# A change to a kernel

A Trainium2 kernel in Tile. Each change is traced through the code before it is run; then its result is given, and at the end why.

## The inputs

From the reference program:

~~~python
D_MODEL = 1024
BATCH = 1
SEQ = 2048
DEPTH = 1
DEC_BATCH = 1
DEC_SEQ = 256
PAST_LEN = 128
D_PLE = 256
CHUNK = 64
N_DIR = 2
EPS = 1e-6
GLA_HEADS = 4
GLA_KEY = D_MODEL // 2
GLA_VAL = D_MODEL
GLA_DK = GLA_KEY // GLA_HEADS
GLA_DV = GLA_VAL // GLA_HEADS
GLA_RANK = 16
GLA_TAU = 16.0
SSD_WIDTH = D_MODEL
SSD_HEADDIM = 64
SSD_HEADS = SSD_WIDTH // SSD_HEADDIM
SSD_GROUPS = 4
SSD_HPG = SSD_HEADS // SSD_GROUPS
SSD_STATE = 128
SSD_CONV = 5
SSD_XBC = SSD_WIDTH + 2 * SSD_GROUPS * SSD_STATE
MIX_WIDTH = GLA_VAL + SSD_WIDTH
SPLIT_SIZES = (GLA_KEY, GLA_KEY, GLA_VAL, GLA_VAL, N_DIR * GLA_RANK,
               SSD_WIDTH, SSD_XBC, N_DIR * SSD_HEADS)
IN_WIDTH = (2 * GLA_KEY + 2 * GLA_VAL + N_DIR * GLA_RANK
            + SSD_WIDTH + SSD_XBC + N_DIR * SSD_HEADS)
kernel_name = "hybrid_gla_ssd_parallel_encoder"
_drawn_inputs = setup_inputs
def setup_inputs(seed: int = 0) -> dict:
    key = jax.random.key(seed)
    ks = jax.random.split(key, 24)
    nrm = jax.random.normal
    f32 = jnp.float32
    dt0 = jnp.exp(jax.random.uniform(ks[12], (DEPTH, N_DIR, SSD_HEADS), f32,
                                     float(np.log(1e-3)), float(np.log(1e-1))))
    return {
        "x_prompt": nrm(ks[0], (BATCH, SEQ, D_MODEL), f32),
        "x_sample": nrm(ks[1], (DEC_BATCH, DEC_SEQ, D_MODEL), f32),
        "p_prompt": nrm(ks[2], (DEPTH, BATCH, SEQ, D_PLE), f32),
        "p_sample": nrm(ks[3], (DEPTH, DEC_BATCH, DEC_SEQ, D_PLE), f32),
        "norm_g": 1.0 + 0.02 * nrm(ks[4], (DEPTH, D_MODEL), f32),
        "w_in": nrm(ks[5], (DEPTH, D_MODEL, IN_WIDTH), f32) * D_MODEL ** -0.5,
        "w_gla_gate": nrm(ks[6], (DEPTH, N_DIR, GLA_RANK, GLA_KEY), f32) * GLA_RANK ** -0.5,
        "b_gla_gate": 0.1 * nrm(ks[7], (DEPTH, N_DIR, GLA_KEY), f32),
        "gla_onorm_g": 1.0 + 0.02 * nrm(ks[8], (DEPTH, GLA_DV), f32),
        "conv_w": nrm(ks[9], (DEPTH, SSD_CONV, SSD_XBC), f32) * SSD_CONV ** -0.5,
        "conv_b": 0.02 * nrm(ks[10], (DEPTH, SSD_XBC), f32),
        "dt_bias": dt0 + jnp.log(-jnp.expm1(-dt0)),
        "a_log": jnp.log(jax.random.uniform(ks[11], (DEPTH, N_DIR, SSD_HEADS), f32, 1.0, 16.0)),
        "d_skip": 1.0 + 0.1 * nrm(ks[13], (DEPTH, SSD_HEADS), f32),
        "ssd_norm_g": 1.0 + 0.02 * nrm(ks[14], (DEPTH, SSD_WIDTH), f32),
        "w_out": nrm(ks[15], (DEPTH, MIX_WIDTH, D_MODEL), f32) * MIX_WIDTH ** -0.5,
        "w_ple_gate": nrm(ks[16], (DEPTH, D_MODEL, D_MODEL), f32) * D_MODEL ** -0.5,
        "w_ple_proj": nrm(ks[17], (DEPTH, D_PLE, D_MODEL), f32) * D_PLE ** -0.5,
        "ple_norm_g": 1.0 + 0.02 * nrm(ks[18], (DEPTH, D_MODEL), f32),
        "final_norm_g": 1.0 + 0.02 * nrm(ks[19], (D_MODEL,), f32),
    }
def setup_inputs(seed=0):
    import zlib
    import numpy as np
    out = dict(_drawn_inputs(seed))
    spreads = {}
    factors = {'norm_g': 2.942,
     'b_gla_gate': 4.23,
     'gla_onorm_g': 23.759,
     'conv_b': 20.976,
     'ssd_norm_g': 42.888,
     'ple_norm_g': 200.0,
     'final_norm_g': 22.763,
     'd_skip': 63.655}
    for name, (base, spread) in spreads.items():
        noise = np.random.default_rng([zlib.crc32(name.encode()), seed]).standard_normal(out[name].shape)
        drawn = base * np.exp(spread * noise) if base else spread * noise
        out[name] = __import__('jax').numpy.asarray(drawn.astype(out[name].dtype))
    for name, factor in factors.items():
        out[name] = (out[name] * factor).astype(out[name].dtype)
    return out
~~~

## The kernel

This version passes the check below. Parts that the changes do not touch are left out, as marked.

~~~python
import math
from contextlib import ExitStack
import concourse.bass as bass
import concourse.tile as tile
from concourse import mybir
from concourse._compat import with_exitstack
F32 = mybir.dt.float32
F32R = mybir.dt.float32r
AF = mybir.ActivationFunctionType
ALU = mybir.AluOpType
PSUM = bass.MemoryType.PSUM
DRAM = bass.MemoryType.DRAM
P = 128
T = 256
C = 128
NBP, NBS = 8, 1
NB = NBP + NBS
NT = NB * T
KT = 8
NH = 4
EPS = 1e-6
TAU = 16.0
QS = 128 ** -0.5
CLAMP = -70.0 * TAU
@with_exitstack
def hybrid(ctx, tc, xT, pT, wsec, wsmall, wlast, wproj, wgate, bgate, norm_g, gla_g,
           conv_w, conv_b, dt_bias, a_log, d_skip, ssd_g, ple_g, fin_g, out):
    nc = tc.nc
    ve, sc, po, te, sy = nc.vector, nc.scalar, nc.gpsimd, nc.tensor, nc.sync
    const = ctx.enter_context(tc.tile_pool(name="const", bufs=1))
    dram = ctx.enter_context(tc.tile_pool(name="scratch", bufs=1, space=DRAM))
    wpool = ctx.enter_context(tc.tile_pool(name="wpool", bufs=1))
    upool = ctx.enter_context(tc.tile_pool(name="upool", bufs=1))
    pp = ctx.enter_context(tc.tile_pool(name="pp", bufs=1, space=PSUM))
    def bank(tag, shape, name):
        return pp.tile(shape, F32, name=name, tag=tag, bufs=3 if tag == "pj" else 5)
    uD = [dram.tile([P, KT, T], F32, name=f"uD{b}") for b in range(NB)]
    cumD = [dram.tile([P, NH, 2, T], F32, name=f"cumD{b}") for b in range(NB)]
    fbD = [dram.tile([32, T], F32, name=f"fbD{b}") for b in range(NB)]
    ebD = [dram.tile([32, T], F32, name=f"ebD{b}") for b in range(NB)]
    mixD = [[dram.tile([P, 2, T], F32, name=f"mixD{b}_{s}") for s in range(8)] for b in range(NB)]
    ssD = [[dram.tile([1, T], F32, name=f"ssD{b}_{s}") for s in range(8)] for b in range(NB)]
    zD = [dram.tile([P, 2, T], F32, name=f"zD{b}") for b in range(NB)]
    UD = [[dram.tile([P, 2, T], F32, name=f"UD{b}_{q}") for q in range(2)] for b in range(NB)]
    hD = [dram.tile([P, KT, T], F32, name=f"hD{b}") for b in range(NB)]
    h1D = [dram.tile([P, KT, T], F32, name=f"h1D{b}") for b in range(NB)]
    ident = const.tile([P, P], F32, name="ident")
    po.memset(ident, 0.0)
    po.affine_select(out=ident, in_=ident, compare_op=ALU.not_equal, fill=1.0, base=0,
                     pattern=[[-1, P]], channel_multiplier=1)
    ones = const.tile([P, P], F32, name="ones")
    ve.memset(ones, 1.0)
    mask = const.tile([P, 2, C], F32, name="mask")
    po.memset(mask, 0.0)
    po.affine_select(out=mask[:, 0, :], in_=mask[:, 0, :], compare_op=ALU.is_gt, fill=1.0, base=0,
                     pattern=[[-1, C]], channel_multiplier=1)
    po.affine_select(out=mask[:, 1, :], in_=mask[:, 1, :], compare_op=ALU.is_ge, fill=1.0, base=0,
                     pattern=[[1, C]], channel_multiplier=-1)
    floor = const.tile([P, C], F32, name="floor")
    ve.memset(floor, CLAMP)
    zero32 = const.tile([32, C], F32, name="zero32")
    ve.memset(zero32, 0.0)
    eps = const.tile([P, 1], F32, name="eps")
    ve.memset(eps, EPS)
    eps4 = const.tile([P, 1], F32, name="eps4")
    ve.memset(eps4, 4.0 * EPS)
    def vec(name, src, shape, scale=None):
        t = const.tile(shape, F32, name=name)
        sy.dma_start(t, src)
        if scale is not None:
            ve.tensor_scalar(t, t, scale, None, ALU.mult)
        return t
    g_in = vec("g_in", norm_g, [P, KT])
    g_gla = vec("g_gla", gla_g, [P, 2], 0.5)
    g_ssd = vec("g_ssd", ssd_g, [P, KT])
    g_ple = vec("g_ple", ple_g, [P, KT], 0.5)
    g_fin = vec("g_fin", fin_g, [P, KT])
    cw = vec("cw", conv_w, [P, 16, 5], 0.5)
    cb = vec("cb", conv_b, [P, 16], 0.5)
    bg = vec("bg", bgate, [P, 2, NH])
    dsk = vec("dsk", d_skip, [P, KT])
    dtb = vec("dtb", dt_bias, [32, 1])
    alog = vec("alog", a_log, [32, 1])
    aneg = const.tile([32, 1], F32, name="aneg")
    sc.activation(aneg, alog, AF.Exp)
    ve.tensor_scalar(aneg, aneg, -1.0, None, ALU.mult)
    dirm = const.tile([32, 2], F32, name="dirm")
    po.memset(dirm, 1.0)
# ... lines 89 to 92 left out
    tm = const.tile([P, 2 * NB, 96], F32, name="tm")
    def split(raw, hi, lo, lo_eng):
        sc.activation(hi, raw, AF.Copy)
        lo_eng.tensor_tensor(lo, raw, hi.bitcast(F32), ALU.subtract)
    def walloc(tag, shape, name, bufs, dt):
        return wpool.tile(shape, dt, name=name, tag=tag, bufs=bufs)
    def load_w(src, tag, alloc=None):
        halves = []
        for kh in range(2):
            raw = upool.tile([P, 4, T], F32, name=f"wr_{tag}_{kh}", tag="uraw", bufs=2)
            sy.dma_start(raw, src[kh])
            hi, lo = ((alloc or walloc)(f"w{q}", [P, 4, T], f"w{q}_{tag}_{kh}", 8, F32R) for q in ("h", "l"))
            split(raw, hi, lo, ve)
            halves.append((hi, lo))
        return halves
    def new_u(name):
        return [tuple(upool.tile([P, 4, T], F32R, name=f"{name}_{q}{kh}", tag=f"u{q}", bufs=3)
                      for q in ("h", "l")) for kh in range(2)]
    def load_u(src, name):
        u = new_u(name)
        for kh in range(2):
            raw = upool.tile([P, 4, T], F32, name=f"{name}_r{kh}", tag="uraw", bufs=2)
            sy.dma_start(raw, src[:, 4 * kh:4 * kh + 4, :])
            split(raw, u[kh][0], u[kh][1], po)
        return u
    def mm3(outs, lhs, rhs, nk=KT):
        for k in range(nk):
            (lh, ll), (rh, rl) = lhs(k), rhs(k)
            te.matmul(outs, lhsT=lh, rhs=rh, start=(k == 0), stop=False, skip_group_check=True)
            te.matmul(outs, lhsT=lh, rhs=rl, start=False, stop=False, skip_group_check=True)
            te.matmul(outs, lhsT=ll, rhs=rh, start=False, stop=(k == nk - 1), skip_group_check=True)
    def wcols(w, f):
        return lambda k: tuple(t[:, k % 4, f * P:(f + 1) * P] for t in w[k // 4])
    def wfull(w):
        return lambda k: tuple(t[:, k % 4, :] for t in w[k // 4])
    def ucols(u, c=None):
        if c is None:
            return lambda k: tuple(t[:, k % 4, :] for t in u[k // 4])
        return lambda k: tuple(t[:, k % 4, c * C:(c + 1) * C] for t in u[k // 4])
    def proj_f(w, u, name):
        ps = bank("pj", [P, 2, T], name)
        for f in range(2):
            mm3(ps[:, f, :], wcols(w, f), ucols(u))
        return ps
    def proj_t(w, u, name):
        ps = bank("pj", [P, 2, T], name)
        for c in range(2):
            mm3(ps[:, c, :], ucols(u, c), wfull(w))
        return ps
    def rstd(ss, r, n, e):
        sc.activation(r, ss, AF.Sqrt, bias=e[:, 0:1], scale=1.0 / n)
        ve.reciprocal(r, r)
    def sum_k(sq, s, eng):
        eng.tensor_tensor(sq[:, 0:4, :], sq[:, 0:4, :], sq[:, 4:8, :], ALU.add)
        eng.tensor_tensor(sq[:, 0:2, :], sq[:, 0:2, :], sq[:, 2:4, :], ALU.add)
        eng.tensor_tensor(s, sq[:, 0, :], sq[:, 1, :], ALU.add)
    def seq_edges(b):
        return b in (0, NBP), b in (NBP - 1, NB - 1)
    with ExitStack() as mctx:
        mp = mctx.enter_context(tc.tile_pool(name="mix", bufs=1))
        def tmp(tag, shape, name, bufs, dt=F32):
            return mp.tile(shape, dt, name=name, tag=tag, bufs=bufs)
# ... lines 155 to 168 left out
        def prep(b):
            nm = f"p{b}"
            xs, sums = [], []
            for kh in range(2):
                x = tmp("t4k", [P, 4, T], f"{nm}x{kh}", 4)
                sy.dma_start(x, xT[b][:, 4 * kh:4 * kh + 4, :])
                sq = upool.tile([P, 4, T], F32, name=f"{nm}sq{kh}", tag="uraw", bufs=2)
# ... lines 176 to 187 left out
            for kh in range(2):
                x = xs[kh]
                for k in range(4):
                    ve.scalar_tensor_tensor(x[:, k, :], x[:, k, :], g_in[:, 4 * kh + k:4 * kh + k + 1], r, ALU.mult,
                                            ALU.mult)
                sy.dma_start(uD[b][:, 4 * kh:4 * kh + 4, :], x)
                split(x, u[kh][0], u[kh][1], po)
            return u
        def prep_gates(b, u):
            nm = f"g{b}"
            ps = bank("pj", [64, T], nm + "ps")
            mm3(ps, lambda k: (wsm[0][:, k, :], wsm[1][:, k, :]), ucols(u))
            lr = tmp("t1k", [96, T], nm + "lr", 7, F32R)
            sc.activation(lr[32:64], ps[32:64], AF.Copy)
            sc.activation(lr[64:96], ps[32:64], AF.Copy)
            ve.tensor_tensor(lr[0:32], ps[32:64], lr[32:64].bitcast(F32), ALU.subtract)
            xd = tmp("t1k", [32, T], nm + "xd", 7)
            ve.tensor_scalar(xd, ps[0:32], dtb[:, 0:1], None, ALU.add)
            ed = tmp("t1k", [32, T], nm + "ed", 7)
            sc.activation(ed, xd, AF.Abs)
            sc.activation(ed, ed, AF.Exp, scale=-1.0)
            for hp in range(2):
                e = tmp("t4k", [P, 2, 2, T], f"{nm}e{hp}", 4)
                m = tmp("t4k", [P, 2, 2, T], f"{nm}m{hp}", 4)
                for hh in range(2):
                    h = 2 * hp + hh
                    pg = bank("pm", [P, 2, T], f"{nm}pg{h}")
                    for d in range(2):
                        te.matmul(pg[:, d, :], lhsT=wg[:, d, h * P:(h + 1) * P], rhs=lr, start=True, stop=True)
                        sc.activation(e[:, hh, d, :], pg[:, d, :], AF.Abs, bias=bg[:, d, h:h + 1])
                        ve.tensor_scalar(m[:, hh, d, :], pg[:, d, :], bg[:, d, h:h + 1], 0.0, ALU.add, ALU.min)
                sc.activation(e, e, AF.Exp, scale=-1.0)
                sc.activation(e, e, AF.Ln, bias=1.0)
                if hp == 0:
                    sc.activation(ed, ed, AF.Ln, bias=1.0)
                po.tensor_tensor(m, m, e, ALU.subtract)
                for hh in range(2):
                    for c in range(2):
                        f = m[:, hh, 0, c * C:(c + 1) * C]
                        ve.tensor_tensor_scan(e[:, hh, 0, c * C:(c + 1) * C], f, floor, 0.0, ALU.add, ALU.max)
                        rev = lambda t: bass.AP(t.tensor, t[:, hh, 1, c * C + C - 1:c * C + C].offset,
                                                [list(t.ap[0]), [-1, C]])
                        ve.tensor_tensor_scan(rev(e), rev(m), floor, 0.0, ALU.add, ALU.max)
                sy.dma_start(cumD[b][:, 2 * hp:2 * hp + 2], e)
            st = tmp("t1k", [96, T], nm + "st", 7)
            ve.scalar_tensor_tensor(ed, xd, 0.0, ed, ALU.max, ALU.add)
            ve.tensor_copy(st[32:64], ed)
            ad = tmp("t1k", [32, T], nm + "ad", 7)
            ve.tensor_scalar(ad, ed, aneg[:, 0:1], None, ALU.mult)
            fw = tmp("t1k", [32, T], nm + "fw", 7)
            tl = tmp("t1k", [32, T], nm + "tl", 7)
            for c in range(2):
                cs = slice(c * C, (c + 1) * C)
                ve.tensor_tensor_scan(fw[:, cs], ad[:, cs], zero32, 0.0, ALU.add, ALU.add)
                rev = lambda t: bass.AP(t.tensor, t[:, c * C + C - 1:c * C + C].offset, [list(t.ap[0]), [-1, C]])
                ve.tensor_tensor_scan(rev(tl), rev(ad), zero32, 0.0, ALU.add, ALU.add)
            ve.tensor_scalar(tl, tl, dirm[:, 1:2], None, ALU.mult)
            ve.scalar_tensor_tensor(st[0:32], fw, dirm[:, 0:1], tl, ALU.mult, ALU.add)
            for c in range(2):
                cs = slice(c * C, (c + 1) * C)
                sc.activation(tl[:, cs], st[0:32, cs], AF.Exp, scale=-1.0, bias=fw[:, c * C + C - 1:c * C + C])
            ve.tensor_tensor(st[64:96], tl, ed, ALU.mult)
            ex = tmp("t1k", [32, T], nm + "ex", 7)
            sc.activation(ex, st[0:32], AF.Exp)
            sy.dma_start(fbD[b], st[0:32])
            sy.dma_start(ebD[b], ex)
            pt = bank("pm", [P, 2, 96], nm + "pt")
            for c in range(2):
                te.transpose(pt[:, c, :], st[:, c * C:(c + 1) * C], ident[0:96, 0:96])
            sc.activation(tm[:, 2 * b:2 * b + 2, :], pt, AF.Copy)
        class Sec:
            def __init__(self, i):
                self.i, self.kind, self.h = i, "gs"[i % 2], i // 2
                self.d1 = i % 2
                self.y1, self.U, self.qd, self.ac = {}, {}, {}, {}
                self.S = {0: None, 1: None}
                self.ms = self.h if self.kind == "g" else NH + self.h
        def chunks(d):
            return (0, 1) if d == 0 else (1, 0)
        def fresh(d, b, c):
            first, last = seq_edges(b)
            return (first and c == 0) if d == 0 else (last and c == 1)
        def storage(s, b):
            nm = f"s{s.i}b{b}"
            s.y1[b] = tmp("y1", [P, 2, 2, C], nm + "y1", 10)
            s.U[b] = tmp("U", [P, 2, T], nm + "U", 3)
            s.qd[b] = tmp("qd", [P, T], nm + "qd", 10)
            s.ac[b] = tmp("ac", [P, 2, 4], nm + "ac", 11)
        def new_state(s, d, nm):
            return tmp("S", [P, T], nm, 4)
        def state_step(s, d, b, c, a, U, nm):
            old = None if fresh(d, b, c) else s.S[d]
            S = new_state(s, d, nm)
            if old is None:
                ve.tensor_copy(S, U)
            elif s.kind == "g":
                ve.scalar_tensor_tensor(S, old, a, U, ALU.mult, ALU.add)
            else:
                ve.tensor_tensor(S.rearrange("p (r e) -> p r e", e=64), old.rearrange("p (r e) -> p r e", e=64),
                                 a.unsqueeze(2).to_broadcast([P, 4, 64]), ALU.mult)
                ve.tensor_tensor(S, S, U, ALU.add)
            s.S[d] = S
        def gla_first(s, b, pq, v):
            nm = f"s{s.i}b{b}f"
            d1, d2 = s.d1, 1 - s.d1
            storage(s, b)
            cm = tmp("t2k", [P, 2, T], nm + "cm", 9)
            sy.dma_start(cm, cumD[b][:, s.h])
            E = tmp("t2k", [P, 2, T], nm + "E", 9)
            En = tmp("t2k", [P, 2, T], nm + "En", 9)
            sc.activation(E, cm, AF.Exp, scale=1.0 / TAU)
            sc.activation(En, cm, AF.Exp, scale=-1.0 / TAU)
            q1 = tmp("t1k", [P, T], nm + "q1", 7)
            qt = {d1: q1, d2: s.qd[b]}
            for d in range(2):
                ve.scalar_tensor_tensor(qt[d], pq[:, 0, :], QS, E[:, d, :], ALU.mult, ALU.mult)
            kt = tmp("t2k", [P, 2, T], nm + "kt", 9)
            ve.tensor_tensor(kt, pq[:, 1, :].unsqueeze(1).to_broadcast([P, 2, T]), En, ALU.mult)
            kh = tmp("t2k", [P, 2, T], nm + "kh", 9)
            acol = lambda d, c: E[:, d, c * C + (C - 1) * (1 - d):c * C + (C - 1) * (1 - d) + 1]
            for d in range(2):
                for c in range(2):
                    ve.tensor_scalar(kh[:, d, c * C:(c + 1) * C], kt[:, d, c * C:(c + 1) * C], acol(d, c), None, ALU.mult)
            for c in range(2):
                ve.tensor_copy(s.ac[b][:, c, 0:1], acol(d2, c))
            pa = bank("pm", [P, 2, 2, C], nm + "pa")
            for c in range(2):
                for d in range(2):
                    cs = slice(c * C, (c + 1) * C)
                    te.matmul(pa[:, c, d, :], lhsT=kt[:, d, cs], rhs=qt[d][:, cs], start=True, stop=True,
                              skip_group_check=True)
            am = tmp("t2k", [P, 2, 2, C], nm + "am", 9)
            ve.tensor_tensor(am, pa, mask.unsqueeze(1).to_broadcast([P, 2, 2, C]), ALU.mult)
            att = tmp("t1k", [P, 2, C], nm + "att", 7)
            po.tensor_tensor(att, am[:, :, 0, :], am[:, :, 1, :], ALU.add)
            pt = bank("pm", [P, 2, 2, C], nm + "pt")
            for d in range(2):
                for c in range(2):
                    te.transpose(pt[:, d, c, :], kh[:, d, c * C:(c + 1) * C], ident)
            kT = tmp("t2k", [P, 2, 2, C], nm + "kT", 9)
            sc.activation(kT, pt, AF.Copy)
            py = bank("pm", [P, 2, 2, C], nm + "py")
            for c in chunks(d1):
                cs = slice(c * C, (c + 1) * C)
                pu = bank("pm", [P, 2, T], f"{nm}pu{c}")
                for d in (d1, d2):
                    te.matmul(pu[:, d, :], lhsT=kT[:, d, c, :], rhs=v[:, c, :], start=True, stop=True,
                              skip_group_check=True)
                inter = not fresh(d1, b, c)
                for f in range(2):
                    te.matmul(py[:, c, f, :], lhsT=v[:, c, f * P:(f + 1) * P], rhs=att[:, c, :], start=True,
                              stop=not inter, skip_group_check=True)
                    if inter:
                        te.matmul(py[:, c, f, :], lhsT=s.S[d1][:, f * P:(f + 1) * P], rhs=q1[:, cs], start=False,
                                  stop=True, skip_group_check=True)
                state_step(s, d1, b, c, acol(d1, c), pu[:, d1, :], f"{nm}S{c}")
                sc.activation(s.U[b][:, c, :], pu[:, d2, :], AF.Copy)
            sc.activation(s.y1[b], py, AF.Copy)
            sy.dma_start(UD[b][s.i % 2], s.U[b])
# ... lines 347 to 362 left out
        def ebc(d, g, b, nm):
            t = tmp("t2k", [P, 2, T], nm, 9)
            src = ebD[b]
            for hh in range(2):
                sy.dma_start(t[64 * hh:64 * hh + 64],
                             bass.AP(src.tensor, src.offset + (16 * d + 4 * g + hh) * T, [[0, 64], [2 * T, 2], [1, T]]))
            return t
        def ssd_first(s, b, xc):
# ... lines 371 to 415 left out
            for c in chunks(d1):
# ... lines 417 to 425 left out
                G = tmp("t2k", [P, 4, C], f"{nm}G{c}", 9)
# ... lines 427 to 444 left out
            for f in range(2):
                xv = xc[:, f, :].rearrange("p (c i) -> p c i", c=2)
                D = dsk[:, 2 * g + f:2 * g + f + 1]
# ... lines 448 to 456 left out
        def final(s, b, pz, z_is_ready):
            nm = f"s{s.i}b{b}l"
            d2 = 1 - s.d1
            if z_is_ready:
                zz = pz
            else:
                zz = gate_z(pz, nm)
            U = tmp("U", [P, 2, T], nm + "U", 3)
            sy.dma_start(U, UD[b][s.i % 2])
            allfresh = all(fresh(d2, b, c) for c in range(2))
            pf = None if allfresh else bank("pm", [P, 2, 2, C], nm + "pf")
            for c in chunks(d2):
                cs = slice(c * C, (c + 1) * C)
                if not fresh(d2, b, c):
                    for f in range(2):
                        te.matmul(pf[:, c, f, :], lhsT=s.S[d2][:, f * P:(f + 1) * P], rhs=s.qd[b][:, cs], start=True,
                                  stop=True, skip_group_check=True)
                a = s.ac[b][:, c, 0:1] if s.kind == "g" else s.ac[b][:, c, :]
                state_step(s, d2, b, c, a, U[:, c, :], f"{nm}S{c}")
            o = tmp("t2k", [P, 2, T], nm + "o", 9)
            ov = o.rearrange("p f (c i) -> p c f i", c=2)
            e2 = ebc(d2, s.h, b, nm + "e2") if s.kind == "s" else None
            for c in range(2):
                if fresh(d2, b, c):
                    po.tensor_copy(ov[:, c], s.y1[b][:, c])
                elif s.kind == "g":
                    ve.tensor_tensor(ov[:, c], pf[:, c], s.y1[b][:, c], ALU.add)
                else:
                    ve.tensor_tensor(ov[:, c], pf[:, c], e2.rearrange("p f (c i) -> p c f i", c=2)[:, c], ALU.mult)
                    po.tensor_tensor(ov[:, c], ov[:, c], s.y1[b][:, c], ALU.add)
            w = tmp("t2k", [P, 2, T], nm + "w", 9)
            po.tensor_tensor(w, o, zz, ALU.mult)
            sy.dma_start(mixD[b][s.ms], w)
            sq = tmp("t2k", [P, 2, T], nm + "sq", 9)
            sc.activation(sq, o if s.kind == "g" else w, AF.Square)
            po.tensor_tensor(sq[:, 0, :], sq[:, 0, :], sq[:, 1, :], ALU.add)
            ps = bank("pm", [P, T], nm + "ps")
            te.matmul(ps, lhsT=ones, rhs=sq[:, 0, :], start=True, stop=True)
            row = tmp("t1k", [1, T], nm + "row", 7)
            sc.activation(row, ps[0:1, :], AF.Copy)
            sy.dma_start(ssD[b][s.ms], row)
        def gate_z(pz, nm):
            th = tmp("t2k", [P, 2, T], nm + "th", 9)
            sc.activation(th, pz, AF.Tanh, scale=0.5)
            zz = tmp("t2k", [P, 2, T], nm + "zz", 9)
            ve.scalar_tensor_tensor(zz, th, 1.0, pz, ALU.add, ALU.mult)
            return zz
        prev = None
        xrs = {}
        for i in range(8):
            s = Sec(i)
            order = list(range(NB)) if s.d1 == 0 else list(range(NB - 1, -1, -1))
            wa = load_w(wsec[3 * i], f"a{i}")
            wb = load_w(wsec[3 * i + 1], f"b{i}")
            wz = load_w(wsec[3 * i - 1], f"z{i - 1}") if i else None
            wz7 = load_w(wsec[23], "z7") if i == 7 else None
            late = []
            def conv_ready(b):
                xc = ssd_conv(s, b, xrs[b])
                ssd_first(s, b, xc)
            for n, b in enumerate(order):
                if i == 0:
                    u = prep(b)
                    prep_gates(b, u)
                else:
                    u = load_u(uD[b], f"u{i}_{b}")
                pz = proj_f(wz, u, f"pz{i}_{b}") if i else None
                if pz is not None:
                    pz = gate_z(pz, f"z{i}_{b}")
                if i == 7:
                    p7 = proj_f(wz7, u, f"pz7_{b}")
                    sy.dma_start(zD[b], gate_z(p7, f"z8_{b}"))
                if s.kind == "g":
                    pq = proj_f(wa, u, f"pq{i}_{b}")
                    pv = proj_t(wb, u, f"pv{i}_{b}")
                    v = tmp("t2k", [P, 2, T], f"v{i}_{b}", 9)
                    sc.activation(v, pv, AF.Copy)
                    gla_first(s, b, pq, v)
                else:
                    xr = tmp("xr", [P, 4, T + 4], f"xr{i}_{b}", 3)
                    first, last = seq_edges(b)
                    px = proj_f(wa, u, f"px{i}_{b}")
                    sc.activation(xr[:, 0:2, 2:T + 2], px, AF.Copy)
                    pb = proj_f(wb, u, f"pb{i}_{b}")
                    sc.activation(xr[:, 2:4, 2:T + 2], pb, AF.Copy)
                    xrs[b] = xr
                    if first:
# ... lines 544 to 546 left out
                    if not last:
                        po.tensor_copy(xr[:, :, T + 2:T + 4], xrs[b + 1][:, :, 2:4])
                        po.tensor_copy(xrs[b + 1][:, :, 0:2], xr[:, :, T:T + 2])
                        conv_ready(b + 1)
                    if first:
                        conv_ready(b)
                if prev is not None:
                    final(prev, b, pz, True)
            prev = s
        wo = [load_w(wlast[n], f"oa{n}") for n in range(4)]
        def mix_block(b, half, r, name):
            u = new_u(name)
            for kh in range(2):
                raw = upool.tile([P, 4, T], F32, name=f"{name}_r{kh}", tag="uraw", bufs=2)
                for q in range(2):
                    sy.dma_start(raw[:, 2 * q:2 * q + 2, :], mixD[b][4 * half + 2 * kh + q])
                for k in range(4):
                    kk = 4 * kh + k
                    g = g_gla[:, kk % 2:kk % 2 + 1] if half == 0 else g_ssd[:, kk:kk + 1]
                    rr = r[:, kk // 2, :] if half == 0 else r[:, 0, :]
                    ve.scalar_tensor_tensor(raw[:, k, :], raw[:, k, :], g, rr, ALU.mult, ALU.mult)
                split(raw, u[kh][0], u[kh][1], po)
            return u
        for b in range(NB):
            zz = tmp("t2k", [P, 2, T], f"zz8_{b}", 9)
            sy.dma_start(zz, zD[b])
            final(prev, b, zz, True)
            r = tmp("t4k", [P, 4, T], f"rg{b}", 4)
            for h in range(NH):
                src = ssD[b][h]
                sy.dma_start(r[:, h, :], bass.AP(src.tensor, src.offset, [[0, P], [1, T]]))
            rstd(r, r, 256.0, eps)
            u = mix_block(b, 0, r, f"mg{b}")
            for n in range(4):
                x = tmp("t2k", [P, 2, T], f"x8_{b}_{n}", 9)
                sy.dma_start(x, xT[b][:, 2 * n:2 * n + 2, :])
                ps = proj_f(wo[n], u, f"oa{b}_{n}")
                ve.tensor_tensor(x, ps, x, ALU.add)
                sy.dma_start(h1D[b][:, 2 * n:2 * n + 2, :], x)
    with ExitStack() as lctx:
        lp = lctx.enter_context(tc.tile_pool(name="last", bufs=1))
        def tmp(tag, shape, name, bufs, dt=F32):
            return lp.tile(shape, dt, name=name, tag=tag, bufs=bufs)
        wo = [load_w(wlast[4 + n], f"ob{n}", tmp) for n in range(4)]
        for b in range(NB):
            nm = f"o{b}"
            rs = tmp("t4k", [P, 4, T], nm + "rs", 1)
            for g in range(4):
                src = ssD[b][4 + g]
                sy.dma_start(rs[:, g, :], bass.AP(src.tensor, src.offset, [[0, P], [1, T]]))
            po.tensor_tensor(rs[:, 0:2, :], rs[:, 0:2, :], rs[:, 2:4, :], ALU.add)
            po.tensor_tensor(rs[:, 0, :], rs[:, 0, :], rs[:, 1, :], ALU.add)
            rr = tmp("t1k", [P, 1, T], nm + "rr", 4)
            rstd(rs[:, 0, :], rr[:, 0, :], 1024.0, eps4)
            u = mix_block(b, 1, rr, nm + "ms")
            for n in range(4):
                h = tmp("t2k", [P, 2, T], f"{nm}h{n}", 4)
# ... lines 604 to 607 left out
    with ExitStack() as lctx:
        lp = lctx.enter_context(tc.tile_pool(name="last2", bufs=1))
# ... lines 610 to 665 left out
def _layout(inputs):
    import numpy as np
    a = {n: np.asarray(v) for n, v in inputs.items()}
    def feat_major(m):
        return np.ascontiguousarray(m.reshape(NB, T, -1, P).transpose(0, 3, 2, 1))
    def cols(w):
        k, m = w.shape
        return w.reshape(k // 512, 4, P, m // T, T).transpose(3, 0, 2, 1, 4)
    def pervec(v):
        return np.ascontiguousarray(v.reshape(-1, P).T)
    d = {}
    d["xT"] = feat_major(np.concatenate([a["x_prompt"][0], a["x_sample"][0]], 0))
    d["pT"] = feat_major(np.concatenate([a["p_prompt"][0, 0], a["p_sample"][0, 0]], 0))
    w = a["w_in"][0]
    offs = np.cumsum([0, 512, 512, 1024, 1024, 32, 1024, 2048, 32])
    q, k, v, zg, lr, zs, xbc, dt = [w[:, offs[n]:offs[n + 1]] for n in range(8)]
    secs = []
    for h in range(NH):
        s1, s2 = slice(h * P, (h + 1) * P), slice(h * T, (h + 1) * T)
        secs += [q[:, s1], k[:, s1], v[:, s2], zg[:, s2]]
        secs += [xbc[:, s2], xbc[:, 1024 + h * P:1024 + (h + 1) * P], xbc[:, 1536 + h * P:1536 + (h + 1) * P], zs[:, s2]]
    d["wsec"] = np.ascontiguousarray(cols(np.concatenate(secs, 1)))
    d["wsmall"] = np.ascontiguousarray(np.concatenate([dt, lr], 1).reshape(KT, P, 64).transpose(1, 0, 2))
    wo = a["w_out"][0]
    d["wlast"] = np.ascontiguousarray(np.concatenate([cols(wo[:1024]), cols(wo[1024:]), cols(a["w_ple_gate"][0])], 0))
    d["wproj"] = np.ascontiguousarray(a["w_ple_proj"][0].reshape(2, P, 1024).transpose(1, 0, 2))
    d["wgate"] = np.ascontiguousarray(a["w_gla_gate"][0])
    d["bgate"] = np.ascontiguousarray(a["b_gla_gate"][0].reshape(2, NH, P).transpose(2, 0, 1))
    d["norm_g"] = pervec(a["norm_g"][0])
    d["gla_g"] = pervec(a["gla_onorm_g"][0])
    d["conv_w"] = np.ascontiguousarray(a["conv_w"][0].reshape(5, 16, P).transpose(2, 1, 0))
    d["conv_b"] = pervec(a["conv_b"][0])
    d["dt_bias"] = np.ascontiguousarray(a["dt_bias"][0].reshape(32, 1))
    d["a_log"] = np.ascontiguousarray(a["a_log"][0].reshape(32, 1))
    d["d_skip"] = pervec(np.repeat(a["d_skip"][0], 64))
    d["ssd_g"] = pervec(a["ssd_norm_g"][0])
    d["ple_g"] = pervec(a["ple_norm_g"][0])
    d["fin_g"] = pervec(a["final_norm_g"])
    return d
def _build(shapes):
    import concourse.bacc as _bacc
    nc = _bacc.Bacc("TRN2", target_bir_lowering=False, num_devices=1)
    args = [nc.dram_tensor(n, s, F32, kind="ExternalInput").ap() for n, s in shapes.items()]
    args.append(nc.dram_tensor("out", (NB, P, KT, T), F32, kind="ExternalOutput").ap())
    with tile.TileContext(nc) as tc:
        hybrid(tc, *args)
    return nc
def kernel(**inputs):
    import numpy as np
    from concourse.bass_utils import run_bass_kernel_spmd as _run
    arrays = _layout(inputs)
    nc = _build({n: v.shape for n, v in arrays.items()})
    r = _run(nc, [arrays], core_ids=[0])
    y = np.asarray(r.results[0]["out"]).transpose(0, 3, 2, 1).reshape(NT, 1024)
    return (np.ascontiguousarray(y[:NBP * T])[None], np.ascontiguousarray(y[NBP * T:])[None])
~~~

## The check

Each version is built for the chip and then run in the instruction-level simulator with its race detector on. The run must end, and the outputs must be finite and agree with the reference within bounds. A version can fail by a data race, a semaphore race, a deadlock, NaN or inf, wrong values, a read of memory that it has not written, or a refusal by the build. The simulator fills memory that was never written with NaN and refuses most reads of bytes that still belong to an earlier tile. Tile gives a tile its slot at its first write; tiles of one tag take their slots in the order in which the code first writes them, while other ready work may be reordered; a deadlock over slots is found when the kernel is built.

## Change 1, to the kernel above

~~~diff
--- before.py
+++ after.py
@@ -21,10 +21,10 @@
 EPS = 1e-6
 TAU = 16.0
 QS = 128 ** -0.5
-CLAMP = -70.0 * TAU
+CLAMP = -40.0 * TAU
 @with_exitstack
 def hybrid(ctx, tc, xT, pT, wsec, wsmall, wlast, wproj, wgate, bgate, norm_g, gla_g,
-           conv_w, conv_b, dt_bias, a_log, d_skip, ssd_g, ple_g, fin_g, out):
+           conv_w, conv_b, dt_bias, a_log, d_skip, ssd_g, ple_g, fin_g, levels, out):
     nc = tc.nc
     ve, sc, po, te, sy = nc.vector, nc.scalar, nc.gpsimd, nc.tensor, nc.sync
     const = ctx.enter_context(tc.tile_pool(name="const", bufs=1))
@@ -35,13 +35,14 @@
     def bank(tag, shape, name):
         return pp.tile(shape, F32, name=name, tag=tag, bufs=3 if tag == "pj" else 5)
     uD = [dram.tile([P, KT, T], F32, name=f"uD{b}") for b in range(NB)]
-    cumD = [dram.tile([P, NH, 2, T], F32, name=f"cumD{b}") for b in range(NB)]
+    laD = [dram.tile([NH, P, 2, T], F32, name=f"laD{b}") for b in range(NB)]
     fbD = [dram.tile([32, T], F32, name=f"fbD{b}") for b in range(NB)]
     ebD = [dram.tile([32, T], F32, name=f"ebD{b}") for b in range(NB)]
-    mixD = [[dram.tile([P, 2, T], F32, name=f"mixD{b}_{s}") for s in range(8)] for b in range(NB)]
-    ssD = [[dram.tile([1, T], F32, name=f"ssD{b}_{s}") for s in range(8)] for b in range(NB)]
+    mixD = [dram.tile([8, P, 2, T], F32, name=f"mixD{b}") for b in range(NB)]
+    ssD = [dram.tile([8, 1, T], F32, name=f"ssD{b}") for b in range(NB)]
     zD = [dram.tile([P, 2, T], F32, name=f"zD{b}") for b in range(NB)]
     UD = [[dram.tile([P, 2, T], F32, name=f"UD{b}_{q}") for q in range(2)] for b in range(NB)]
+    SbD = [dram.tile([2, P, T], F32, name=f"SbD{b}") for b in range(NB)]
     hD = [dram.tile([P, KT, T], F32, name=f"hD{b}") for b in range(NB)]
     h1D = [dram.tile([P, KT, T], F32, name=f"h1D{b}") for b in range(NB)]
     ident = const.tile([P, P], F32, name="ident")
@@ -58,8 +59,10 @@
                      pattern=[[1, C]], channel_multiplier=-1)
     floor = const.tile([P, C], F32, name="floor")
     ve.memset(floor, CLAMP)
-    zero32 = const.tile([32, C], F32, name="zero32")
-    ve.memset(zero32, 0.0)
+    zero = const.tile([P, C], F32, name="zero")
+    ve.memset(zero, 0.0)
+    fmin = const.tile([P, 2], F32, name="fmin")
+    ve.memset(fmin, 0.0)
     eps = const.tile([P, 1], F32, name="eps")
     ve.memset(eps, EPS)
     eps4 = const.tile([P, 1], F32, name="eps4")
@@ -221,14 +224,7 @@
                 if hp == 0:
                     sc.activation(ed, ed, AF.Ln, bias=1.0)
                 po.tensor_tensor(m, m, e, ALU.subtract)
-                for hh in range(2):
-                    for c in range(2):
-                        f = m[:, hh, 0, c * C:(c + 1) * C]
-                        ve.tensor_tensor_scan(e[:, hh, 0, c * C:(c + 1) * C], f, floor, 0.0, ALU.add, ALU.max)
-                        rev = lambda t: bass.AP(t.tensor, t[:, hh, 1, c * C + C - 1:c * C + C].offset,
-                                                [list(t.ap[0]), [-1, C]])
-                        ve.tensor_tensor_scan(rev(e), rev(m), floor, 0.0, ALU.add, ALU.max)
-                sy.dma_start(cumD[b][:, 2 * hp:2 * hp + 2], e)
+                sy.dma_start(laD[b][2 * hp:2 * hp + 2].rearrange("h p d t -> p h d t"), m)
             st = tmp("t1k", [96, T], nm + "st", 7)
             ve.scalar_tensor_tensor(ed, xd, 0.0, ed, ALU.max, ALU.add)
             ve.tensor_copy(st[32:64], ed)
@@ -238,9 +234,9 @@
             tl = tmp("t1k", [32, T], nm + "tl", 7)
             for c in range(2):
                 cs = slice(c * C, (c + 1) * C)
-                ve.tensor_tensor_scan(fw[:, cs], ad[:, cs], zero32, 0.0, ALU.add, ALU.add)
+                ve.tensor_tensor_scan(fw[:, cs], ad[:, cs], zero[0:32], 0.0, ALU.add, ALU.add)
                 rev = lambda t: bass.AP(t.tensor, t[:, c * C + C - 1:c * C + C].offset, [list(t.ap[0]), [-1, C]])
-                ve.tensor_tensor_scan(rev(tl), rev(ad), zero32, 0.0, ALU.add, ALU.add)
+                ve.tensor_tensor_scan(rev(tl), rev(ad), zero[0:32], 0.0, ALU.add, ALU.add)
             ve.tensor_scalar(tl, tl, dirm[:, 1:2], None, ALU.mult)
             ve.scalar_tensor_tensor(st[0:32], fw, dirm[:, 0:1], tl, ALU.mult, ALU.add)
             for c in range(2):
@@ -287,12 +283,22 @@
                                  a.unsqueeze(2).to_broadcast([P, 4, 64]), ALU.mult)
                 ve.tensor_tensor(S, S, U, ALU.add)
             s.S[d] = S
+        def chunk_sums(cm, la, bound, op):
+            for c in range(2):
+                cs = slice(c * C, (c + 1) * C)
+                ve.tensor_tensor_scan(cm[:, 0, cs], la[:, 0, cs], bound, 0.0, ALU.add, op)
+                rev = lambda t: bass.AP(t.tensor, t[:, 1, c * C + C - 1:c * C + C].offset, [list(t.ap[0]), [-1, C]])
+                ve.tensor_tensor_scan(rev(cm), rev(la), bound, 0.0, ALU.add, op)
         def gla_first(s, b, pq, v):
             nm = f"s{s.i}b{b}f"
             d1, d2 = s.d1, 1 - s.d1
             storage(s, b)
+            la = tmp("t2k", [P, 2, T], nm + "la", 9)
+            sy.dma_start(la, laD[b][s.h])
             cm = tmp("t2k", [P, 2, T], nm + "cm", 9)
-            sy.dma_start(cm, cumD[b][:, s.h])
+            chunk_sums(cm, la, floor, ALU.max)
+            ve.tensor_tensor(fmin, fmin, cm[:, 0, C - 1::C], ALU.min)
+            ve.tensor_tensor(fmin, fmin, cm[:, 1, 0::C], ALU.min)
             E = tmp("t2k", [P, 2, T], nm + "E", 9)
             En = tmp("t2k", [P, 2, T], nm + "En", 9)
             sc.activation(E, cm, AF.Exp, scale=1.0 / TAU)
@@ -484,17 +490,19 @@
                 else:
                     ve.tensor_tensor(ov[:, c], pf[:, c], e2.rearrange("p f (c i) -> p c f i", c=2)[:, c], ALU.mult)
                     po.tensor_tensor(ov[:, c], ov[:, c], s.y1[b][:, c], ALU.add)
+            emit(nm, s.kind, b, s.ms, o, zz)
+        def emit(nm, kind, b, ms, o, zz):
             w = tmp("t2k", [P, 2, T], nm + "w", 9)
             po.tensor_tensor(w, o, zz, ALU.mult)
-            sy.dma_start(mixD[b][s.ms], w)
+            sy.dma_start(mixD[b][ms], w)
             sq = tmp("t2k", [P, 2, T], nm + "sq", 9)
-            sc.activation(sq, o if s.kind == "g" else w, AF.Square)
+            sc.activation(sq, o if kind == "g" else w, AF.Square)
             po.tensor_tensor(sq[:, 0, :], sq[:, 0, :], sq[:, 1, :], ALU.add)
             ps = bank("pm", [P, T], nm + "ps")
             te.matmul(ps, lhsT=ones, rhs=sq[:, 0, :], start=True, stop=True)
             row = tmp("t1k", [1, T], nm + "row", 7)
             sc.activation(row, ps[0:1, :], AF.Copy)
-            sy.dma_start(ssD[b][s.ms], row)
+            sy.dma_start(ssD[b][ms], row)
         def gate_z(pz, nm):
             th = tmp("t2k", [P, 2, T], nm + "th", 9)
             sc.activation(th, pz, AF.Tanh, scale=0.5)
@@ -553,7 +561,6 @@
                 if prev is not None:
                     final(prev, b, pz, True)
             prev = s
-        wo = [load_w(wlast[n], f"oa{n}") for n in range(4)]
         def mix_block(b, half, r, name):
             u = new_u(name)
             for kh in range(2):
@@ -567,6 +574,151 @@
                     ve.scalar_tensor_tensor(raw[:, k, :], raw[:, k, :], g, rr, ALU.mult, ALU.mult)
                 split(raw, u[kh][0], u[kh][1], po)
             return u
+        def exact_att(nm, att, q, k, cm, cs, lv):
+            pa = bank("pm", [P, C], nm + "pd")
+            te.matmul(pa, lhsT=k[:, cs], rhs=q[:, cs], start=True, stop=True)
+            ve.tensor_tensor(att, pa, ident, ALU.mult)
+            B = C // 2
+            for l in range(7):
+                n = C // (2 * B)
+                ex = tmp("t1k", [P, 2, C], f"{nm}ex{l}", 7)
+                qe, ke = (ex[:, j].rearrange("p (n h b) -> p n h b", h=2, b=B) for j in range(2))
+                cf, cb_ = (cm[:, d, cs].rearrange("p (n h b) -> p n h b", h=2, b=B) for d in range(2))
+                rf = cf[:, :, 0, B - 1:B].to_broadcast([P, n, B])
+                rb = cb_[:, :, 1, 0:1].to_broadcast([P, n, B])
+                ve.tensor_tensor(qe[:, :, 1, :], cf[:, :, 1, :], rf, ALU.subtract)
+                ve.tensor_tensor(qe[:, :, 0, :], cb_[:, :, 0, :], rb, ALU.subtract)
+                ve.tensor_tensor(ke[:, :, 0, :], rf, cf[:, :, 0, :], ALU.subtract)
+                ve.tensor_tensor(ke[:, :, 1, :], rb, cb_[:, :, 1, :], ALU.subtract)
+                sc.activation(ex, ex, AF.Exp, scale=1.0 / TAU)
+                ve.tensor_tensor(ex[:, 0], ex[:, 0], q[:, cs], ALU.mult)
+                ve.tensor_tensor(ex[:, 1], ex[:, 1], k[:, cs], ALU.mult)
+                pa = bank("pm", [P, C], f"{nm}pa{l}")
+                te.matmul(pa, lhsT=ex[:, 1], rhs=ex[:, 0], start=True, stop=True)
+                am = tmp("t1k", [P, C], f"{nm}am{l}", 7)
+                ve.tensor_tensor(am, pa, lv[:, l, :], ALU.mult)
+                ve.tensor_tensor(att, att, am, ALU.add)
+                B //= 2
+        def gla_exact(h):
+            nm = "x"
+            w = {}
+            for n, key in enumerate(("qk", "v", "z")):
+                w[key] = []
+                for kh in range(2):
+                    t = walloc("wh", [P, 4, T], f"{nm}w{key}{kh}", 8, F32)
+                    sy.dma_start(t, wsec[6 * h + n, kh])
+                    w[key].append(t)
+            lv = tmp("t4k", [P, 7, C], nm + "lv", 4)
+            sy.dma_start(lv, levels)
+            def load(b, tag):
+                u = [upool.tile([P, 4, T], F32, name=f"{nm}{tag}{b}{kh}", tag="u" + "hl"[kh], bufs=3) for kh in range(2)]
+                for kh in range(2):
+                    sy.dma_start(u[kh], uD[b][:, 4 * kh:4 * kh + 4, :])
+                return u
+            def px_f(dst, key, f, u):
+                for k in range(KT):
+                    te.matmul(dst, lhsT=w[key][k // 4][:, k % 4, f * P:(f + 1) * P], rhs=u[k // 4][:, k % 4, :],
+                              start=(k == 0), stop=(k == KT - 1), skip_group_check=True)
+            def kv(b, u, tag):
+                ps = bank("pj", [P, 2, T], f"{nm}{tag}pk{b}")
+                px_f(ps[:, 1, :], "qk", 1, u)
+                pv = bank("pj", [P, 2, T], f"{nm}{tag}pv{b}")
+                for c in range(2):
+                    for k in range(KT):
+                        te.matmul(pv[:, c, :], lhsT=u[k // 4][:, k % 4, c * C:(c + 1) * C],
+                                  rhs=w["v"][k // 4][:, k % 4, :], start=(k == 0), stop=(k == KT - 1),
+                                  skip_group_check=True)
+                v = tmp("t2k", [P, 2, T], f"{nm}{tag}v{b}", 9)
+                sc.activation(v, pv, AF.Copy)
+                return ps, v
+            def decays(b, tag):
+                la = tmp("t2k", [P, 2, T], f"{nm}{tag}la{b}", 9)
+                sy.dma_start(la, laD[b][h])
+                cm = tmp("t2k", [P, 2, T], f"{nm}{tag}cm{b}", 9)
+                chunk_sums(cm, la, zero, ALU.min)
+                return cm
+            def update(b, c, d, cm, k, v, S, tag):
+                n = f"{nm}{tag}{b}{c}"
+                e = c * C + (C - 1) * (1 - d)
+                tot = tmp("tot", [P, 2], n + "tot", 2)
+                ve.tensor_scalar(tot[:, 0:1], cm[:, d, e:e + 1], 1.0 / TAU, None, ALU.mult)
+                sc.activation(tot[:, 1:2], tot[:, 0:1], AF.Exp)
+                kh = tmp("t1k", [P, C], n + "kh", 7)
+                sc.activation(kh, cm[:, d, c * C:(c + 1) * C], AF.Exp, scale=-1.0 / TAU, bias=tot[:, 0:1])
+                ve.tensor_tensor(kh, kh, k[:, c * C:(c + 1) * C], ALU.mult)
+                pt = bank("pm", [P, C], n + "pt")
+                te.transpose(pt, kh, ident)
+                kT = tmp("t1k", [P, C], n + "kT", 7)
+                sc.activation(kT, pt, AF.Copy)
+                pu = bank("pm", [P, T], n + "pu")
+                te.matmul(pu, lhsT=kT, rhs=v[:, c, :], start=True, stop=True)
+                S2 = tmp("S", [P, T], n + "S", 4)
+                ve.scalar_tensor_tensor(S2, S, tot[:, 1:2], pu, ALU.mult, ALU.add)
+                return S2
+            def state0(n):
+                S = tmp("S", [P, T], n, 4)
+                ve.memset(S, 0.0)
+                return S
+            for b in range(NB - 1, -1, -1):
+                u = load(b, "a")
+                pk, v = kv(b, u, "a")
+                k = tmp("t1k", [P, T], f"{nm}ak{b}", 7)
+                sc.activation(k, pk[:, 1, :], AF.Copy)
+                cm = decays(b, "a")
+                for c in (1, 0):
+                    if fresh(1, b, c):
+                        S = state0(f"{nm}aS0{b}")
+                    sy.dma_start(SbD[b][c], S)
+                    S = update(b, c, 1, cm, k, v, S, "a")
+            for b in range(NB):
+                u = load(b, "b")
+                pq, v = kv(b, u, "b")
+                px_f(pq[:, 0, :], "qk", 0, u)
+                pz = bank("pj", [P, 2, T], f"{nm}pz{b}")
+                for f in range(2):
+                    px_f(pz[:, f, :], "z", f, u)
+                zz = gate_z(pz, f"{nm}z{b}")
+                qk = tmp("t2k", [P, 2, T], f"{nm}qk{b}", 9)
+                sc.activation(qk[:, 0, :], pq[:, 0, :], AF.Copy, scale=QS)
+                sc.activation(qk[:, 1, :], pq[:, 1, :], AF.Copy)
+                q, k = qk[:, 0, :], qk[:, 1, :]
+                cm = decays(b, "b")
+                qt = tmp("t2k", [P, 2, T], f"{nm}qt{b}", 9)
+                sc.activation(qt, cm, AF.Exp, scale=1.0 / TAU)
+                ve.tensor_tensor(qt, qt, q.unsqueeze(1).to_broadcast([P, 2, T]), ALU.mult)
+                o = tmp("t2k", [P, 2, T], f"{nm}o{b}", 9)
+                for c in range(2):
+                    cs = slice(c * C, (c + 1) * C)
+                    if fresh(0, b, c):
+                        S = state0(f"{nm}bS0{b}")
+                    Sb = tmp("U", [P, T], f"{nm}Sb{b}{c}", 3)
+                    sy.dma_start(Sb, SbD[b][c])
+                    att = tmp("t1k", [P, C], f"{nm}att{b}{c}", 7)
+                    exact_att(f"{nm}{b}{c}", att, q, k, cm, cs, lv)
+                    py = bank("pm", [P, 2, C], f"{nm}py{b}{c}")
+                    for f in range(2):
+                        fs = slice(f * P, (f + 1) * P)
+                        te.matmul(py[:, f, :], lhsT=v[:, c, fs], rhs=att, start=True, stop=False, skip_group_check=True)
+                        te.matmul(py[:, f, :], lhsT=S[:, fs], rhs=qt[:, 0, cs], start=False, stop=False,
+                                  skip_group_check=True)
+                        te.matmul(py[:, f, :], lhsT=Sb[:, fs], rhs=qt[:, 1, cs], start=False, stop=True,
+                                  skip_group_check=True)
+                    sc.activation(o[:, :, cs], py, AF.Copy)
+                    S = update(b, c, 0, cm, k, v, S, "b")
+                emit(f"{nm}e{b}", "g", b, h, o, zz)
+        ind = const.tile([P, 2], F32, name="ind")
+        ve.tensor_scalar(ind, fmin, 0.999 * CLAMP, None, ALU.is_le)
+        pn = bank("pm", [1, 2], "pn")
+        te.matmul(pn, lhsT=ones[:, 0:1], rhs=ind, start=True, stop=True)
+        cnt = const.tile([1, 2], F32, name="cnt")
+        ve.tensor_copy(cnt, pn)
+        ve.tensor_tensor(cnt[:, 0:1], cnt[:, 0:1], cnt[:, 1:2], ALU.add)
+        flag = const.tile([1, 1], mybir.dt.int32, name="flag")
+        ve.tensor_copy(flag, cnt[:, 0:1])
+        with tc.If(nc.values_load(flag[0:1, 0:1], min_val=0, max_val=2 * P) > 0):
+            with tc.For_i(0, NH, 1) as h:
+                gla_exact(h)
+        wo = [load_w(wlast[n], f"oa{n}") for n in range(4)]
         for b in range(NB):
             zz = tmp("t2k", [P, 2, T], f"zz8_{b}", 9)
             sy.dma_start(zz, zD[b])
@@ -701,6 +853,9 @@
     d["ssd_g"] = pervec(a["ssd_norm_g"][0])
     d["ple_g"] = pervec(a["ple_norm_g"][0])
     d["fin_g"] = pervec(a["final_norm_g"])
+    i = np.arange(C)
+    lv = [(i[:, None] // (2 * n) == i // (2 * n)) & (i[:, None] // n != i // n) for n in (64, 32, 16, 8, 4, 2, 1)]
+    d["levels"] = np.ascontiguousarray(np.stack(lv, 1).astype(np.float32))
     return d
 def _build(shapes):
     import concourse.bacc as _bacc
~~~

### Trace

1. The diff, hunk by hunk.
- CLAMP goes from -1120 to -640; `hybrid` gains `levels` before `out`.
- DRAM: `cumD` becomes `laD` [NH,P,2,T]; `mixD`, `ssD` become one tile per block with a leading 8; `SbD` is new.
- Constants: `zero` [P,C] replaces `zero32`; `fmin` [P,2] is new.
- `prep_gates` stores raw `m` instead of scanned `e`; the SSD scans use `zero[0:32]`.
- `chunk_sums` is new; `gla_first` loads `la` (tag t2k), scans it and updates `fmin`.
- The tail of `final` moves into `emit`.
- The load of `wo` moves below new code: `exact_att`, `gla_exact`, a flag, `tc.If`, `tc.For_i`.
- `_layout` adds `d["levels"]`.

2. Argument order. `_build` makes arguments in the order of the dict and then `out`. `d["levels"]` is set after `d["fin_g"]`, so it binds to `levels`. `np.stack(lv, 1)` over seven [128,128] masks gives [128,7,128], the shape of `lv` [P,7,C].

3. Gate store. `laD[b][2*hp:2*hp+2].rearrange("h p d t -> p h d t")` is [128,2,2,256], and `m` is [P,2,2,T]. For hp=0 heads 0 and 1 are stored, for hp=1 heads 2 and 3. `m` is complete after `po.tensor_tensor(m, m, e, ALU.subtract)`, an access Tile tracks. The read `laD[b][s.h]` is [P,2,T], the shape of `la`. All nine blocks are written at i=0, with the read of a block after `prep_gates(b, u)`.

4. Scans. For c=0, direction 0 covers columns 0..127 and direction 1 starts at 127 with step -1; c=1 covers 128..255. All of `cm` is written before the Exp reads. `floor` is [P,C] and so fits the operand. `zero[0:32]` is [32,C], memset to 0, which equals the old `zero32`.

5. `fmin`. `cm[:, 0, C - 1::C]` picks 127 and 255, `cm[:, 1, 0::C]` picks 0 and 128: both [P,2], the chunk totals. The gates are at most 0, so a clamped sum stays at -640 to the chunk's end, and `fmin <= 0.999 * CLAMP` detects it. `fmin` is memset to 0 before its first use.

6. Is the clamp reached with these inputs? Normalised rows times 2.942 give low-rank values of spread near 2.9; a gate column of norm about 1 (at most near 1.6) gives spread 3 to 5; the bias is 0.42 times a normal. The mean of -logsigmoid is then about 1.3, near 3 for the worst channel, so a chunk sums to about -170, worst near -400. Neither -640 nor -1120 is met. The change of CLAMP alters no value, and the flag should be 0. This is an estimate, not a certainty; if it is wrong, the exact branch runs and must be right too.

7. t2k slots, 9. An even section writes th, zz, v, la, cm, E, En, kt, kh, am, kT, then o, e2, w, sq for the previous section. Kept to the end are zz, v, E, kT. `la` frees after the scans, `cm` after both Exps and the `fmin` reads, En after kt, kt after its matmuls, kh after the transposes. At kh the live ones of these are at most zz, v, la, cm, E, En, kt, kh, which is eight. `am` is the ninth, and no early release waits on a later tile. No cycle.

8. DRAM reshapes. `mixD[b][ms]` is [P,2,T] and `ssD[b][ms]` is [1,T]. `bass.AP(src.tensor, src.offset, ...)` now takes `src` from an indexed tile, so its offset carries the row: ssD[b][4+g] starts at (4+g)*256. `mix_block` reads index `4*half + 2*kh + q`, at most 7.

9. The flag. `ind` [P,2] is 0 or 1; matmul with `ones[:, 0:1]` gives [1,2] in `pn`, by TensorE into PSUM. VectorE copies it to `cnt`, adds the halves (at most 256 = 2*P) and casts to int32. Each read follows its write, on partition 0. The bound `max_val=2 * P` holds.

10. The branch must still build: slots. Weights take six "wh" slots of 8. Would `wo` have blocked them? It fills all 8, but it now loads after the branch. Earlier weights have their last readers in section 7. `lv` is 3584 B in a t4k slot of 4096. `Sb` uses U (3 slots); S chains two tiles at a time in 4 slots; `tot` has 2. t1k in pass two holds att, then ex and am of a level, later kh and kT: within 7. t2k in pass two keeps v, zz, qk, cm, qt, o, plus w and sq: 8 of 9. Section 7's y1, qd and ac tiles survive untouched, because `gla_exact` uses none of those tags.

11. The branch: PSUM. "pj" holds pq, pv, pz: 3 of 3, with pv freed by its copy. "pm" holds py plus pt and pu: under 5. In pq, [:,1,:] completes before [:,0,:] starts in the same bank. The Trainium skill's PSUM page says the first matmul of a group clears bits, not data, so the finished half survives. In py each f group finishes before the next starts.

12. The branch: values and operands. `wsec[6 * h + n, kh]`: each head's columns are q|k, v, zg, x, B|C, z, six blocks of 256, so n=0,1,2 are right. At level B=64 n=1, at B=1 n=64; every view is [P,n,B], and all of `ex` is written before Exp. Pass one starts at b=8, c=1, where `fresh(1,8,1)` sets S; pass two at b=0, c=0. `SbD[b][c]` is written in pass one for all 18 chunks and read in pass two. GpSimd work in `emit` touches SBUF only. Every VectorE operand pair has at most one PSUM tensor input and starts at partition 0.

13. `emit` writes rows 0..3 of `mixD` and `ssD` over the ordinary results. The later `final(prev, ...)` writes row 7, and the reads come after the branch, which Tile schedules as one unit.

14. Space. Growth is fmin, ind, cnt, flag at 32 B each and two `tot` at 32 B: 192 B per partition. The printed tiles put the pools near 208 KiB, but the gate and small weights and further tiles are declared in lines left out, so the total cannot be formed. A refusal for space is a residual risk only.

15. Left out: parts of prep, ssd_conv and ssd_first, including how `wsm` and `wg` are made. The diff shows no edit there, and no name that those parts could have used vanishes unreplaced, as far as printed lines show: `cumD` and `zero32` are replaced at every printed use.

16. Weighing. No certain fault was found. The riskiest access is the runtime-indexed work on DRAM tiles and weights inside `tc.For_i` within `tc.If`. At run time it is likely closed by the flag of 0 expected. Next come space and the builder's handling of the dynamic indices. The forecast is a pass.

Verdict before the run: it passes the check (chance of passing: 73 in 100).

### Result

The version passed the check.

## Why change 1 passed

A near version deadlocked:

~~~text
DeadlockException: Deadlock detected!
Tile wr_oa1_0_26699 (needed by I-26700, InstDMACopy from kernel.py::106) is waiting for a slot of tag 'uraw' of pool 'upool' (bufs=2); all of that tag's slots are held by wr_oa0_0_26687, wr_oa0_1_26693.
Tile xa81tot_23168 (needed by I-23097, BassTileConditionalBlock from kernel.py::718) is waiting for a slot of tag 'ac' of pool 'mix' (bufs=11); only 9 of that tag's slots are held (by s7b0ac_22905, s7b1ac_22758, s7b2ac_22363, s7b3ac_21969, s7b4ac_21575, s7b5ac_21181, s7b6ac_20787, s7b7ac_20398, s7b8ac_19767), but this control-flow block can't start until as many are free as its body uses.
[cut]
~~~

From that version to this one:

~~~diff
--- before.py
+++ after.py
@@ -641,5 +641,5 @@
                 n = f"{nm}{tag}{b}{c}"
                 e = c * C + (C - 1) * (1 - d)
-                tot = tmp("ac", [P, 2], n + "tot", 11)
+                tot = tmp("tot", [P, 2], n + "tot", 2)
                 ve.tensor_scalar(tot[:, 0:1], cm[:, d, e:e + 1], 1.0 / TAU, None, ALU.mult)
                 sc.activation(tot[:, 1:2], tot[:, 0:1], AF.Exp)
~~~

The change could most easily have broken at slot supply on entry to the conditional block that holds `gla_exact`. The message gives the rule: the block "can't start until as many are free as its body uses".

In the near version the decay total was `tmp("ac", [P, 2], n + "tot", 11)`. Section 7's `storage` had filled nine `ac` slots, s7b0 to s7b8. They are read by `final(prev, b, zz, True)`, which stands after the block in the code. So 11 - 9 = 2 slots could be free, the body asked for more (the message does not print how many), and the nine could not be released before the block. That is a cycle, found at build time, so nothing reached a chip.

The line `tot = tmp("tot", [P, 2], n + "tot", 2)` removes it: nothing outside the body holds that tag, so both slots are free on entry.

The other nine-tile holdings of section 7, `y1` and `qd` with 10 slots each, share no tag with the body. The `uraw` line is likely a consequence: wr_oa0_0 and wr_oa0_1 belong to `wo`, whose `wh` and `wl` tiles are first written after the block.

Whether the flag was nonzero, so that the exact branch executed in the passing simulation, is not shown.

The trace in hindsight. The forecast was right. Step 10 decided it: "`tot` has 2" and section 7's tiles survive because `gla_exact` "uses none of those tags". It did not state the entry rule, that a block waits for all the slots its body uses; its slot counts were of peak use inside the body, and of tiles from outside it named only `wo`, the earlier weights and section 7's.

Recounted: 3584 B for `lv`, 18 chunks, 192 B of growth, row 7 as the highest.

Step 6 is an estimate, so the result does not show that the flag was 0 or that the branch's values in steps 11 and 12 were exercised. Step 15 rested on left-out lines. The pass settles the space doubt of step 14 and the dynamic-index doubt of step 16 as far as the build goes.

To carry over. When code is put inside a Tile conditional block, check for each tag its body uses how many slots are still held by tiles that the body does not use and whose last reader must run after the block; a block whose body uses more slots than the rest can never start.
